# Reordering the first blocked-product pass, hoisting the rotary tables, and splitting the MLA output projection into an early half interleaved with the GLA output projection

A Trainium2 kernel in Tile, reviewed for correctness before it was run.

## The reference

~~~python
import math
import jax, jax.numpy as jnp
from jax import lax
import numpy as np
D_MODEL = 1024
BATCH = 1
SEQ = 1024
DEPTH = 1
CHUNK = 64
Q_BLOCK = 128
GLA_HEADS = 4
GLA_DK = 128
GLA_DV = 256
GLA_LOWRANK = 16
GLA_GATE_TEMP = 16.0
MLA_HEADS = 8
MLA_Q_LORA = 384
MLA_KV_LORA = 256
MLA_NOPE = 128
MLA_ROPE = 64
MLA_V = 128
ROPE_THETA = 10000.0
D_FF = ((8 * D_MODEL // 3 + 255) // 256) * 256
NORM_EPS = 1e-6
IN_SPLITS = (
    GLA_HEADS * GLA_DK,
    GLA_HEADS * GLA_DK,
    GLA_HEADS * GLA_DV,
    GLA_HEADS * GLA_DV,
    GLA_LOWRANK,
    MLA_Q_LORA,
    MLA_KV_LORA,
    MLA_ROPE,
)
D_IN = sum(IN_SPLITS)
GLA_WIDTH = GLA_HEADS * GLA_DV
MLA_WIDTH = MLA_HEADS * MLA_V
kernel_name = "hybrid_gla_mla_gated_sandwich_block"
def rms_norm(x, g):
    xf = x.astype(jnp.float32)
    y = xf * lax.rsqrt(jnp.mean(xf * xf, axis=-1, keepdims=True) + NORM_EPS)
    return (y * g.astype(jnp.float32)).astype(x.dtype)
def rope_tables(positions):
    inv_freq = 1.0 / (ROPE_THETA ** (jnp.arange(0, MLA_ROPE, 2, dtype=jnp.float32) / MLA_ROPE))
    ang = positions.astype(jnp.float32)[..., None] * inv_freq
    return jnp.cos(ang), jnp.sin(ang)
def apply_rope(x, cos, sin):
    half = x.shape[-1] // 2
    x1 = x[..., :half].astype(jnp.float32)
    x2 = x[..., half:].astype(jnp.float32)
    out = jnp.concatenate([x1 * cos - x2 * sin, x2 * cos + x1 * sin], axis=-1)
    return out.astype(x.dtype)
def gla_branch(h_q, h_k, h_v, h_g, h_a, w_a2, b_a2, gla_norm):
    B, S, _ = h_q.shape
    n_chunks = S // CHUNK
    f32 = jnp.float32
    q = h_q.reshape(B, S, GLA_HEADS, GLA_DK).astype(f32) * (GLA_DK ** -0.5)
    k = h_k.reshape(B, S, GLA_HEADS, GLA_DK).astype(f32)
    v = h_v.reshape(B, S, GLA_HEADS, GLA_DV).astype(f32)
    log_a = jax.nn.log_sigmoid((h_a @ w_a2 + b_a2).astype(f32)) / GLA_GATE_TEMP
    log_a = log_a.reshape(B, S, GLA_HEADS, GLA_DK)
    def to_chunks(t):
        return t.reshape(B, n_chunks, CHUNK, GLA_HEADS, t.shape[-1]).transpose(1, 0, 3, 2, 4)
    q, k, v, log_a = to_chunks(q), to_chunks(k), to_chunks(v), to_chunks(log_a)
    b = jnp.cumsum(log_a, axis=3)
    b_end = b[:, :, :, -1:, :]
    k_dec = k * jnp.exp(b_end - b)
    chunk_decay = jnp.exp(b_end[:, :, :, 0, :])
    def step(state, inp):
        qc, kc, vc, dc = inp
        state = dc[..., None] * state + jnp.einsum('bhck,bhcv->bhkv', kc, vc)
        out = jnp.einsum('bhck,bhkv->bhcv', qc, state)
        return state, out
    state0 = jnp.zeros((B, GLA_HEADS, GLA_DK, GLA_DV), f32)
    _, o = lax.scan(step, state0, (q, k_dec, v, chunk_decay))
    o = o.transpose(1, 0, 3, 2, 4).reshape(B, S, GLA_HEADS, GLA_DV)
    o = rms_norm(o, gla_norm)
    g = h_g.reshape(B, S, GLA_HEADS, GLA_DV).astype(f32)
    o = o * jax.nn.silu(g)
    return o.reshape(B, S, GLA_WIDTH).astype(h_q.dtype)
def mla_branch(c_q, c_kv, k_pe, cos, sin, q_norm, w_uq, kv_norm, w_ukv):
    B, S, _ = c_q.shape
    q = (rms_norm(c_q, q_norm) @ w_uq).reshape(B, S, MLA_HEADS, MLA_NOPE + MLA_ROPE)
    q_nope = q[..., :MLA_NOPE]
    q_pe = apply_rope(q[..., MLA_NOPE:], cos[:, :, None, :], sin[:, :, None, :])
    kv = (rms_norm(c_kv, kv_norm) @ w_ukv).reshape(B, S, MLA_HEADS, MLA_NOPE + MLA_V)
    k_nope = kv[..., :MLA_NOPE]
    v = kv[..., MLA_NOPE:]
    k_pe = apply_rope(k_pe, cos, sin)
    scale = (MLA_NOPE + MLA_ROPE) ** -0.5
    n_blocks = S // Q_BLOCK
    def blocks(t):
        return t.reshape(B, n_blocks, Q_BLOCK, MLA_HEADS, t.shape[-1]).transpose(1, 0, 2, 3, 4)
    key_chunk = jnp.arange(S) // CHUNK
    def attend(args):
        qn_b, qp_b, blk = args
        s = (jnp.einsum('bqhd,bkhd->bhqk', qn_b, k_nope)
             + jnp.einsum('bqhr,bkr->bhqk', qp_b, k_pe)).astype(jnp.float32) * scale
        q_chunk = (blk * Q_BLOCK + jnp.arange(Q_BLOCK)) // CHUNK
        mask = key_chunk[None, :] <= q_chunk[:, None]
        s = jnp.where(mask[None, None], s, -jnp.inf)
        p = jax.nn.softmax(s, axis=-1).astype(v.dtype)
        return jnp.einsum('bhqk,bkhd->bqhd', p, v)
    o = lax.map(attend, (blocks(q_nope), blocks(q_pe), jnp.arange(n_blocks)))
    return o.transpose(1, 0, 2, 3, 4).reshape(B, S, MLA_WIDTH)
def setup_inputs(seed: int = 0) -> dict:
    key = jax.random.key(seed)
    ks = jax.random.split(key, 24)
    f32 = jnp.float32
    def w(k, shape, fan_in):
        return jax.random.normal(k, shape, f32) * (fan_in ** -0.5)
    def gain(k, dim):
        return 1.0 + 0.02 * jax.random.normal(k, (DEPTH, dim), f32)
    x = jax.random.normal(ks[0], (BATCH, SEQ, D_MODEL), f32)
    offsets = jax.random.randint(ks[1], (BATCH, 1), 0, 4096, dtype=jnp.int32)
    positions = offsets + jnp.arange(SEQ, dtype=jnp.int32)[None, :]
    return {
        "x": x,
        "positions": positions,
        "pre_mix_norm": gain(ks[2], D_MODEL),
        "w_in": w(ks[3], (DEPTH, D_MODEL, D_IN), D_MODEL),
        "w_a2": w(ks[4], (DEPTH, GLA_LOWRANK, GLA_HEADS * GLA_DK), GLA_LOWRANK),
        "b_a2": 0.1 * jax.random.normal(ks[5], (DEPTH, GLA_HEADS * GLA_DK), f32),
        "gla_norm": gain(ks[6], GLA_DV),
        "w_o_gla": w(ks[7], (DEPTH, GLA_WIDTH, D_MODEL), GLA_WIDTH),
        "q_norm": gain(ks[8], MLA_Q_LORA),
        "w_uq": w(ks[9], (DEPTH, MLA_Q_LORA, MLA_HEADS * (MLA_NOPE + MLA_ROPE)), MLA_Q_LORA),
        "kv_norm": gain(ks[10], MLA_KV_LORA),
        "w_ukv": w(ks[11], (DEPTH, MLA_KV_LORA, MLA_HEADS * (MLA_NOPE + MLA_V)), MLA_KV_LORA),
        "w_o_mla": w(ks[12], (DEPTH, MLA_WIDTH, D_MODEL), MLA_WIDTH),
        "w_gate": w(ks[13], (DEPTH, D_MODEL, 2 * D_MODEL), D_MODEL),
        "b_gate": 0.02 * jax.random.normal(ks[14], (DEPTH, 2 * D_MODEL), f32),
        "w_out": w(ks[15], (DEPTH, D_MODEL, D_MODEL), D_MODEL),
        "post_mix_norm": gain(ks[16], D_MODEL),
        "pre_ffn_norm": gain(ks[17], D_MODEL),
        "w_ffn_gate": w(ks[18], (DEPTH, D_MODEL, D_FF), D_MODEL),
        "w_ffn_up": w(ks[19], (DEPTH, D_MODEL, D_FF), D_MODEL),
        "w_ffn_down": w(ks[20], (DEPTH, D_FF, D_MODEL), D_FF),
        "post_ffn_norm": gain(ks[21], D_MODEL),
    }
def reference(x, positions, pre_mix_norm, w_in, w_a2, b_a2, gla_norm, w_o_gla,
              q_norm, w_uq, kv_norm, w_ukv, w_o_mla, w_gate, b_gate, w_out,
              post_mix_norm, pre_ffn_norm, w_ffn_gate, w_ffn_up, w_ffn_down,
              post_ffn_norm):
    cos, sin = rope_tables(positions)
    split_points = list(np.cumsum(IN_SPLITS)[:-1])
    for l in range(DEPTH):
        h = rms_norm(x, pre_mix_norm[l])
        proj = h @ w_in[l]
        h_q, h_k, h_v, h_g, h_a, c_q, c_kv, k_pe = jnp.split(proj, split_points, axis=-1)
        y_a = gla_branch(h_q, h_k, h_v, h_g, h_a, w_a2[l], b_a2[l], gla_norm[l]) @ w_o_gla[l]
        y_b = mla_branch(c_q, c_kv, k_pe, cos, sin, q_norm[l], w_uq[l], kv_norm[l], w_ukv[l]) @ w_o_mla[l]
        gates = jax.nn.sigmoid(h @ w_gate[l] + b_gate[l])
        g_a, g_b = jnp.split(gates, 2, axis=-1)
        mixed = (g_a * y_a + g_b * y_b) @ w_out[l]
        x = x + rms_norm(mixed, post_mix_norm[l])
        h = rms_norm(x, pre_ffn_norm[l])
        f = (jax.nn.silu(h @ w_ffn_gate[l]) * (h @ w_ffn_up[l])) @ w_ffn_down[l]
        x = x + rms_norm(f, post_ffn_norm[l])
    return x
_drawn_inputs = setup_inputs
def setup_inputs(seed=0):
    import zlib
    import numpy as np
    out = dict(_drawn_inputs(seed))
    spreads = {}
    factors = {'gla_norm': 27.216,
     'q_norm': 8.0,
     'kv_norm': 8.0,
     'b_gate': 8.0,
     'post_mix_norm': 3.474,
     'pre_ffn_norm': 3.449,
     'post_ffn_norm': 16.398,
     'b_a2': 3.849}
    for name, (base, spread) in spreads.items():
        noise = np.random.default_rng([zlib.crc32(name.encode()), seed]).standard_normal(out[name].shape)
        drawn = base * np.exp(spread * noise) if base else spread * noise
        out[name] = __import__('jax').numpy.asarray(drawn.astype(out[name].dtype))
    for name, factor in factors.items():
        out[name] = (out[name] * factor).astype(out[name].dtype)
    return out
~~~

## The kernel before

This version passed the check below.

Parts that the change does not touch are left out, as marked.

~~~python
import math
from contextlib import ExitStack
import concourse.bass as bass
import concourse.tile as tile
from concourse import mybir
F32 = mybir.dt.float32
F32R = mybir.dt.float32r
I32 = mybir.dt.int32
AF = mybir.ActivationFunctionType
ALU = mybir.AluOpType
AX = mybir.AxisListType
PSUM = bass.MemoryType.PSUM
DRAM = bass.MemoryType.DRAM
P = 128
D = 1024
KD = D // P
S = 1024
NT = S // P
H2 = 512
HEADS_A = 4
DV = 256
HEADS_B = 8
CQ = 3
CKV = 2
NOPE = 128
ROPE = 64
DFF = 2816
KF = DFF // P
KH = KF // 2
EPS = 1e-6
MASKED = -3.0e38
INV_FREQ_BITS = [
# ... lines 33 to 37 left out
G_PRE, G_PM, G_PF, G_PO, G_Q, G_KV, G_GLA, G_BG, G_INV, G_ONE = 0, 8, 16, 24, 32, 35, 37, 39, 55, 56
G_N = 57
C_ID, C_ONES, C_REV, C_CH = 0, 128, 256, 384
C_N = 414
NU = 34
NH = 15
NRAW = 12
NW = 7
NPRE = 16
HPRE = 14
def body(tc, a, out):
# ... lines 49 to 51 left out
    cp = ctx.enter_context(tc.tile_pool(name="cp", bufs=1))
    sp = ctx.enter_context(tc.tile_pool(name="sp", bufs=1))
    pp = ctx.enter_context(tc.tile_pool(name="pp", bufs=1, space=PSUM))
    dp = ctx.enter_context(tc.tile_pool(name="dp", bufs=1, space=DRAM))
# ... lines 56 to 59 left out
    def U(shape, dt=F32, name="u"):
        return sp.tile(shape, dt, tag="u", name=nm(name), bufs=NU)
    def Hf(name="h", dt=F32, shape=(P, H2)):
        return sp.tile(list(shape), dt, tag="h", name=nm(name), bufs=NH)
    def A(shape=(P, 2, H2), name="pA"):
        return pp.tile(list(shape), F32, tag="A", name=nm(name), bufs=2)
    def B(shape=(P, H2), name="pB"):
        return pp.tile(list(shape), F32, tag="B", name=nm(name), bufs=4)
    def tiny(n, name="ty"):
        return sp.tile([P, n], F32, tag="tiny", name=nm(name), bufs=16)
# ... lines 70 to 78 left out
    def wraw(src):
        n = src.shape[-1]
        raw = sp.tile([P, H2], F32, tag="raw", name=nm("raw"), bufs=NRAW)[:, :n]
        dma(raw, src)
        return raw
    def wop(src):
        n = src.shape[-1]
        h = sp.tile([P, H2], F32R, tag="wh", name=nm("wh"), bufs=NW)[:, :n]
        l = sp.tile([P, H2], F32R, tag="wl", name=nm("wl"), bufs=NW)[:, :n]
        split(src, h, l)
        return h, l
    def wload(src, n=P):
        res = []
        w = src.shape[-1]
        for c in range(0, w, H2):
            e = min(w, c + H2)
            h, l = wop(wraw(src[:, c:e]))
            for k in range((e - c) // n):
                res.append((h[:, k * n:(k + 1) * n], l[:, k * n:(k + 1) * n]))
        return res
    def cols(t, sl):
        return t[0][:, sl], t[1][:, sl]
    def proj(o, w, acts, sl):
        for kt, t in enumerate(acts):
            mm3(o, w[kt], cols(t, sl), kt == 0, kt == len(acts) - 1)
    HS = [slice(0, 512), slice(512, 1024)]
    ALL = slice(0, H2)
    def run(gen, n=1):
        if gen is not None:
            for _ in range(n):
                if next(gen, None) is None:
                    return
    def finish(gen):
        for _ in gen:
            pass
    bg = []
    def back(n=1):
        while bg and n > 0:
            if next(bg[0], None) is None:
                bg.pop(0)
            else:
                n -= 1
    cst = cp.tile([P, C_N], F32, name="cst")
    gn = cp.tile([P, G_N], F32, name="gn")
# ... lines 123 to 125 left out
    mhalf = cp.tile([P, 1], F32, name="mhalf")
# ... lines 127 to 131 left out
    def norm(sq, dim, box, want_tok=None):
        pst = B(name="p_nrm1")
        sqs = sq if isinstance(sq, list) else [sq]
        for j in range(4):
            for i, s in enumerate(sqs):
                mm(pst[:, 2 * j:2 * j + 2], s[:, j * P:(j + 1) * P], ones[:, 0:2], i == 0, i == len(sqs) - 1)
        v = tiny(4)
        dve.tensor_scalar(v, pst[:, 0:8:2], 1.0 / dim, EPS, op0=ALU.mult, op1=ALU.add)
# ... lines 140 to 147 left out
        act.copy(rb, pb)
        box.append(rb)
    csD = dp.tile([2, 32, 1024], F32, name="csD")
    cnD = dp.tile([5, P, 1024], F32, name="cnD")
    kpD = dp.tile([2, P, 1024], F32, name="kpD")
    crD = dp.tile([5, 2, P, H2], F32, name="crD")
    krD = dp.tile([64, 1024], F32, name="krD")
    oD = dp.tile([8, P, 1024], F32, name="oD")
    gD = dp.tile([7, 4, P, H2], F32, name="gD")
    soD = dp.tile([4, 4, P, H2], F32, name="soD")
    gaD = dp.tile([8, P, 1024], F32, name="gaD")
    maD = dp.tile([8, P, 1024], F32, name="maD")
    mgD = dp.tile([2, 8, P, H2], F32, name="mgD")
    gbD = dp.tile([8, P, 1024], F32, name="gbD")
    omD = dp.tile([8, P, 1024], F32, name="omD")
    x1D = dp.tile([2, 8, P, H2], F32, name="x1D")
    p1D = dp.tile([2, 16, P, H2], F32, name="p1D")
    hnD = dp.tile([8, P, 1024], F32, name="hnD")
    fD = dp.tile([8, KH, P, H2], F32, name="fD")
    sD = dp.tile([4, 4, P, KH * P], F32, name="sD")
    def rotary():
        R = lambda: Hf("rr", F32, (P, 256))
        pos = Hf("pos", I32, (P, 256))
        dma(pos, a["pos"])
        MAGIC = 1.5 * 2 ** 23
        TWO_PI = 2 * math.pi
# ... lines 174 to 227 left out
        for q in range(4):
            dma(csD[0, :, q * 256:(q + 1) * 256], cosT[32 * q:32 * q + 32])
            dma(csD[1, :, q * 256:(q + 1) * 256], sinT[32 * q:32 * q + 32])
    bg.append(rotary())
    kps = [A(name="p_k"), A(name="p_k")] + [B(name="p_k") for _ in range(4)]
    kout = [kps[0][:, 0], kps[0][:, 1], kps[1][:, 0], kps[1][:, 1]] + kps[2:]
    xs, xg = [], []
    sq = U([P, 1024], name="sq")
    for kt in range(KD):
# ... lines 237 to 243 left out
        if kt == 0:
            dma(x[:, HS[1]], a["xT"][kt][:, HS[1]])
        for i, sl in enumerate(pieces):
            act.activation(h[:, sl], x[:, sl], AF.Copy, scale=g(G_PRE + kt))
            dve.scalar_tensor_tensor(l[:, sl], x[:, sl], g(G_PRE + kt), h[:, sl].bitcast(F32), op0=ALU.mult, op1=ALU.subtract)
# ... lines 249 to 254 left out
        else:
            s2 = U([P, 1024], name="s2")
            act.activation(s2, x, AF.Square)
            dve.tensor_tensor(sq, sq, s2, op=ALU.add)
        xs.append(x)
        xg.append((h, l))
        if kt == 0:
            dma(cst, a["cst"])
        else:
            back()
    rtok = cp.tile([P, NT], F32, name="rtok")
# ... lines 266 to 274 left out
    for kt in range(KD):
        for j in range(2):
            mm3(hps[:, j], wha[kt], cols(xg[kt], HS[j]), kt == 0, kt == KD - 1)
        if kt == 0:
            run(nrm[0])
            run(nrm[1])
        elif kt in (1, 3):
            run(nrm[0])
            run(nrm[1])
    back(10)
    hn = []
    for kt in range(KD):
        t = xs[kt]
        for j in range(2):
            dve.scalar_tensor_tensor(t[:, HS[j]], t[:, HS[j]], g(G_PRE + kt), rb[j], op0=ALU.mult, op1=ALU.mult)
        hn.append([])
        for j in range(2):
            hl = U([P, 2, H2], F32R, "hn")
            split(t[:, HS[j]], hl[:, 0], hl[:, 1])
            hn[kt].append((hl[:, 0], hl[:, 1]))
        dma(hnD[kt], t)
        if kt == 1:
# ... lines 297 to 311 left out
    rev = cp.tile([P, P + 30], F32R, name="rev")
    act.copy(rev, cst[:, C_REV:C_REV + P + 30])
    dec = cp.tile([P, HEADS_A, 2 * NT], F32, name="dec")
    def decays():
# ... lines 316 to 318 left out
        for t in range(NT + 1):
            if t < NT:
# ... lines 321 to 330 left out
                split(la, lh, ll)
            if prev is not None:
                u, (ph, pl) = t - 1, prev
                rv = B(name="p_rv")
# ... lines 335 to 352 left out
    def op4(srcs, name):
        res = []
        for s in srcs:
            hl = U([P, 2, H2], F32R, name)
            split(s, hl[:, 0], hl[:, 1])
            res.append((hl[:, 0], hl[:, 1]))
        return res
    def bprod(o, w, bop, first=True):
        h, l = w
        for k in range(4):
            ksl = slice(k * P, (k + 1) * P)
            mm3(o, (h[:, ksl], l[:, ksl]), bop[k], first and k == 0, k == 3, not first)
    def wino(ops, slot, groups, npre, par=0):
        kept = {}
        def prep(gi):
            wn, m0, m1, use = groups[gi]
            r = [[wraw(a[wn][m][:, i * H2:(i + 1) * H2]) for i in range(2)] for m in (m0, m1)]
            sa, sb = U([P, 2, H2], name="sa"), U([P, 2, H2], name="sb")
            d = dict(a11=r[0][0], a12=r[0][1], a22=r[1][1], s1=sa[:, 0], s2=sa[:, 1], s3=sb[:, 0], s4=sb[:, 1])
            if gi < npre:
                kept[gi] = Hf("p1")
                dma(kept[gi], p1D[slot, gi])
            if hasattr(use, "load"):
                for i in (1, 3, 2) if gi < npre else (0, 1, 3, 2):
                    use.load(i)
            dve.tensor_tensor(d["s1"], r[1][0], r[1][1], op=ALU.add)
            dve.tensor_tensor(d["s2"], d["s1"], r[0][0], op=ALU.subtract)
            dve.tensor_tensor(d["s3"], r[0][0], r[1][0], op=ALU.subtract)
            dve.tensor_tensor(d["s4"], r[0][1], d["s2"], op=ALU.subtract)
            return d
        pend = []
        def flush(depth):
            while len(pend) > depth:
                w, f = pend.pop(0)
                f(w)
        def task0(src, f):
            pend.append((wop(src), f))
            flush(2)
        def early1(gi):
            wn, m0, m1, use = groups[gi]
            r = [wraw(a[wn][m0][:, i * H2:(i + 1) * H2]) for i in range(2)]
            st = {}
            if hasattr(use, "load"):
                use.load(0)
            def f1(w):
                st["x"] = B(name="p_pre")
                bprod(st["x"], w, ops["b11"])
                p1 = Hf("p1")
                act.copy(p1, st["x"])
                dma(p1D[slot, gi], p1)
            def f2(w):
                bprod(st["x"], w, ops["b21"], False)
                use(0, st["x"])
            task0(r[0], f1)
            yield 1
            task0(r[1], f2)
            yield 1
        def full(gi, d, nxt, side):
            use = groups[gi][3]
            st = {}
            def banks():
                if (gi + par) % 2:
                    st["y"], st["z"], st["w"], st["x"] = [B(name="p_wb") for _ in range(4)]
                else:
                    q1, q2 = A(name="p_wa"), A(name="p_wa")
                    st["y"], st["z"], st["w"], st["x"] = q1[:, 0], q1[:, 1], q2[:, 0], q2[:, 1]
            def f1(w):
                banks()
                bprod(st["x"], w, ops["b11"])
                st["p1"] = Hf("p1")
                act.copy(st["p1"], st["x"])
            def f6(w):
                if gi < npre:
                    banks()
                    st["p1"] = kept.pop(gi)
                st["u2"], st["u3"] = Hf("u2"), Hf("u3")
                bprod(st["y"], w, ops["t2"])
                dve.tensor_tensor(st["u2"], st["y"], st["p1"], op=ALU.add)
            def f2(w):
                bprod(st["x"], w, ops["b21"], False)
                use(0, st["x"])
            def f7(w):
                bprod(st["y"], w, ops["t3"], False)
                dve.tensor_tensor(st["u3"], st["y"], st["p1"], op=ALU.add)
                if gi < npre:
                    c22()
            def f5(w):
                bprod(st["z"], w, ops["t1"])
                if gi >= npre:
                    c22()
            def c22():
                c = Hf("c22")
                dve.tensor_tensor(c, st["z"], st["u3"], op=ALU.add)
                use(3, c)
            def f4(w):
                bprod(st["w"], w, ops["t4"])
                dve.tensor_tensor(st["u3"], st["w"], st["u3"], op=ALU.add)
                use(2, st["u3"])
            def f3(w):
                bprod(st["z"], w, ops["b22"], False)
                dve.tensor_tensor(st["u2"], st["z"], st["u2"], op=ALU.add)
                use(1, st["u2"])
            res = None
            def task(src, f):
                task0(src, f)
                side(gi)
            if gi >= npre:
                task(d["a11"], f1)
            task(d["s2"], f6)
            if gi >= npre:
                task(d["a12"], f2)
            for n, f in ((("s3", f7), ("s1", f5)) if gi >= npre else (("s1", f5), ("s3", f7))):
                task(d[n], f)
            if nxt is not None:
                res = prep(nxt)
            task(d["a22"], f4)
            task(d["s4"], f3)
            return res
        def early():
            for gi in range(npre):
                yield from early1(gi)
            flush(0)
        def rest(side=lambda gi: None):
            d = prep(0)
            for gi in range(len(groups)):
                d = full(gi, d, gi + 1 if gi + 1 < len(groups) else None, side)
            flush(0)
        return early(), rest, lambda: flush(0)
    def t_ops(ops, b11, b12, b21, b22):
        t3 = Hf("t3")
        dve.tensor_tensor(t3, b22, b12, op=ALU.subtract)
        if len(ops["b22"]) < 4:
            ops["b22"] += op4([b22], "b22")
        yield 1
        dve.tensor_tensor(b12, b12, b11, op=ALU.subtract)
        dve.tensor_tensor(b22, b22, b12, op=ALU.subtract)
        ops["t2"] += op4([b22], "t2")
        ops["t3"] += op4([t3], "t3")
        ops["t1"] += op4([b12], "t1")
        dve.tensor_tensor(b21, b21, b22, op=ALU.subtract)
        ops["t4"] += op4([b21], "t4")
        yield 1
    def spilled_ops(ops, src):
        for p in range(4):
            blk = []
            for q, j in ((p, 0), (p, 1), (p + 4, 0), (p + 4, 1)):
                t = Hf("hb")
                dma(t, src[q][:, HS[j]])
                blk.append(t)
            yield 1
            yield from t_ops(ops, *blk)
    def load4(src):
        t = Hf("ld")
        dma(t, src)
        return op4([t], "ld")[0]
    def down_sums():
        for p in range(4):
            for c in range(0, KH * P, H2):
                e = min(KH * P, c + H2)
                a11, a12, a21, a22 = [wraw(a["wfd"][2 * p + i][:, k * KH * P + c:k * KH * P + e]) for i in range(2) for k in range(2)]
                yield 1
                dve.tensor_tensor(a22, a21, a22, op=ALU.add)
                dve.tensor_tensor(a21, a11, a21, op=ALU.subtract)
                dve.tensor_tensor(a11, a22, a11, op=ALU.subtract)
                dve.tensor_tensor(a12, a12, a11, op=ALU.subtract)
                for i, t in enumerate((a22, a11, a21, a12)):
                    dma(sD[i, p][:, c:e], t)
                yield 1
    def out_sums():
        for p in range(4):
# ... lines 523 to 527 left out
            dve.tensor_tensor(a12, a12, a11, op=ALU.subtract)
            for i, t in enumerate((a22, a11, a21, a12)):
                dma(soD[i, p], t)
            yield 1
    def latent_norm(i):
        m0, n, gcol = ((0, CQ, G_Q), (CQ, CKV, G_KV))[i]
        for j in range(2):
            ts = []
            for m in range(m0, m0 + n):
                t = Hf("cl")
                dma(t, crD[m, j])
                ts.append(t)
            yield 1
            for k, t in enumerate(ts):
                act.activation(t, t, AF.Square)
                if k:
# ... lines 544 to 548 left out
            for m in range(m0, m0 + n):
                t = Hf("cl")
                dma(t, crD[m, j])
                ts.append(t)
            yield 1
            for k, t in enumerate(ts):
                dve.scalar_tensor_tensor(t, t, g(gcol + k), box[0], op0=ALU.mult, op1=ALU.mult)
                dma(cnD[m0 + k][:, HS[j]], t)
# ... lines 557 to 564 left out
    for j in range(2):
        t = Hf("cr")
        act.copy(t, pss[1][:, j])
        dma(crD[2, j], t)
    run(dgen)
    def rot_tables():
        c = U([P, 1024], name="cos")
        s = U([P, 1024], name="sin")
# ... lines 573 to 577 left out
    def rotary_key():
        for j in range(2):
            cs = Hf("kc"), Hf("ks")
            for i in range(2):
                for q in range(2):
                    dma(cs[i][32 * q:32 * q + 32], csD[i][:, HS[j]])
            ct, st = cs
            kr = Hf("kr")[0:64]
            dma(kr, krD[:, HS[j]])
# ... lines 587 to 591 left out
            dve.tensor_tensor(tmp[0:64], kx[0:64], st[0:64], op=ALU.mult)
            dve.tensor_tensor(kr, kr, ct[0:64], op=ALU.mult)
            yield 1
            dve.tensor_tensor(kr, kr, tmp[0:64], op=ALU.add)
            kph, kpl = Hf("kph", F32R), Hf("kpl", F32R)
            split(kr, kph[0:64], kpl[0:64])
            for i, t in enumerate((kph, kpl)):
                for q in range(4):
                    src = slice(32 * (q // 2), 32 * (q // 2) + 32)
                    dma(kpD[i, 32 * q:32 * q + 32, HS[j]], t[src].bitcast(F32))
            yield 1
    bg.append(rotary_key())
    kdm = [[U([P, NT, P], F32R, "kdm") for _ in range(2)] for _ in range(2)]
    qm = [[U([P, NT, P], F32R, "qm") for _ in range(2)] for _ in range(2)]
# ... lines 606 to 610 left out
    QS = P ** -0.5
    def gla_scan(hd, vh):
# ... lines 613 to 663 left out
        for t in range(NT):
            nxt = kvp(t + 1) if t + 1 < NT else None
            r = out(t, *cur)
            yield 1
            if r is not None:
                if todo is not None:
                    tr(*todo)
                todo = (t, r)
            cur = nxt
        yield 1
        tr(*todo)
    def v_proj(hd, vh):
        wv = wload(a["wv"][hd], DV)
        for t4 in range(2):
            ps = A((P, 4, DV), "p_v")
            for tt in range(4):
                for kt in range(KD):
                    mm3(ps[:, tt], cols(hn[kt][t4], slice(tt * P, (tt + 1) * P)), wv[kt], kt == 0, kt == KD - 1)
                if tt == 3:
                    vh.append((U([P, 4, DV], F32R, "vh"), U([P, 4, DV], F32R, "vl")))
                    split(ps, *vh[t4])
                yield 1
# ... lines 686 to 736 left out
    hgroups += [("wg", m, m + 4, og_use(m, m + 4)) for m in range(4)]
    hpre, hrest, hflush = wino(hops, 0, hgroups, HPRE)
    q_evict(pss[0])
    vs = [[] for _ in range(HEADS_A)]
    for _ in v_proj(0, vs[0]):
        run(dgen)
    for _ in range(4):
        run(hpre)
        run(dgen)
    finish(dgen)
    hflush()
    ggen = spilled_ops(hops, hnD)
    def all_sums():
        yield from down_sums()
        yield from out_sums()
    sums = all_sums()
    for hd in range(HEADS_A):
        if hd:
            w = wload(a["wq"][hd])
            ps = A(name="p_q")
            for j in range(2):
                proj(ps[:, j], w, [t[j] for t in hn], ALL)
                finish(sgen)
                back()
            q_evict(ps)
        for e in range(2):
            rsl = slice(64 * e, 64 * e + 64)
            for t2 in range(4):
                tsl = slice(2 * t2, 2 * t2 + 2)
                split(kF[t2][rsl, :, hd * P:(hd + 1) * P], kdm[e][0][rsl, tsl], kdm[e][1][rsl, tsl])
        fill = v_proj(hd + 1, vs[hd + 1]) if hd + 1 < HEADS_A else hpre
        sgen = gla_scan(hd, vs[hd])
        for i in range(NT + 2):
            run(sgen)
            run(fill)
            if 1 <= i < 9:
                run(sums)
            if hd == HEADS_A - 1 and i >= 5:
                run(ggen)
        if hd + 1 < HEADS_A:
            finish(fill)
            back(2)
    back(100)
    for _ in hpre:
        finish(sgen)
        run(ggen)
    finish(ggen)
    lgen = [x for i in range(2) for x in [latent_norm(i)]]
    def side(gi):
        if gi >= 2 and gi % 2 == 0:
            while lgen and next(lgen[0], None) is None:
                lgen.pop(0)
    hrest(side)
    for x in lgen:
        finish(x)
    osets = []
    def out_set(n, res):
        for p in range(4):
            res.append(load4(gD[n, p]))
            yield 1
    oload = out_set(0, osets)
    def gla_out():
        def weights(n, p):
            if n in (0, 1, 5):
                return a["wog"][2 * p + (n == 5)][:, HS[n > 0]]
            return soD[{2: 1, 3: 2, 4: 0, 6: 3}[n], p]
        def use(p, i, src):
            m, j = 2 * p + i // 2, i % 2
            ga = Hf("ga")
            dma(ga, gaD[m][:, HS[j]])
            dve.tensor_tensor(ga, src, ga, op=ALU.mult)
            dma(maD[m][:, HS[j]], ga)
        def halves():
            t = [U([P, 2, H2], name="po") for _ in range(2)]
            return [t[p // 2][:, p % 2] for p in range(4)]
        finish(oload)
        nxt, osets[:] = list(osets), []
        x = [A(name="p_wog") for _ in range(2)]
        x = [x[p // 2][:, p % 2] for p in range(4)]
        for n in range(7):
            ops, nxt = nxt, []
            loader = out_set(n + 1, nxt) if n < 6 else iter(())
            if n == 0:
                p1 = halves()
            elif n == 2:
                y, u2 = [B(name="p_wog") for _ in range(4)], halves()
            bank = x if n in (0, 1, 4, 6) else y
            for p in range(4):
                w = wload(weights(n, p))
                for k in range(4):
                    mm3(bank[p], w[k], ops[k], n in (0, 2, 4, 5) and k == 0, k == 3, n in (1, 3, 6))
                run(loader)
                yield 1
                if n == 0:
                    act.copy(p1[p], x[p])
                elif n == 1:
                    use(p, 0, x[p])
                elif n == 2:
                    dve.tensor_tensor(u2[p], y[p], p1[p], op=ALU.add)
                elif n == 3:
                    dve.tensor_tensor(p1[p], y[p], p1[p], op=ALU.add)
                elif n == 4:
                    t = Hf("c22")
                    dve.tensor_tensor(t, x[p], p1[p], op=ALU.add)
                    use(p, 3, t)
                elif n == 5:
                    dve.tensor_tensor(p1[p], y[p], p1[p], op=ALU.add)
                    use(p, 2, p1[p])
                else:
                    dve.tensor_tensor(u2[p], x[p], u2[p], op=ALU.add)
                    use(p, 1, u2[p])
            finish(loader)
    cn = []
    for i in range(5):
        t = U([P, 1024], name="cnf")
        dma(t, cnD[i])
        h, l = U([P, 1024], F32R, "cnh"), U([P, 1024], F32R, "cnl")
        split(t, h, l)
        cn.append((h, l))
    kp = []
    for i in range(2):
        t = U([P, 1024], F32R, "kp")
        dma(t.bitcast(F32), kpD[i])
        kp.append(t)
    ct, st = rot_tables()
    SC = (NOPE + ROPE) ** -0.5
    qs, vv, qn, kn = {}, {}, {}, {}
    def pair_prep(pr):
        w = wload(a["wqp"][pr])
        q2 = [U([P, 1024], F32R, "qs") for _ in range(2)]
        for j in range(2):
            ps = B(name="p_qp")
            proj(ps, w, cn[:CQ], HS[j])
            tt, r = Hf("qt"), Hf("qr")
            dve.tensor_tensor(tt[0:64], ps[64:128], st[0:64, HS[j]], op=ALU.mult)
            dve.tensor_tensor(tt[64:128], ps[0:64], st[64:128, HS[j]], op=ALU.mult)
            dve.tensor_tensor(r, ps, ct[:, HS[j]], op=ALU.mult)
            dve.tensor_tensor(r, r, tt, op=ALU.add)
            ql = Hf("ql", F32R)
            act.copy(q2[0][:, HS[j]], r)
            dve.tensor_copy(q2[1][:, HS[j]], r)
            dve.tensor_tensor(ql, r, q2[0][:, HS[j]].bitcast(F32), op=ALU.subtract)
            for b in (0, 64):
                dma(q2[0][b + 32:b + 64, HS[j]].bitcast(F32), ql[b:b + 32].bitcast(F32))
                dma(q2[1][b:b + 32, HS[j]].bitcast(F32), ql[b + 32:b + 64].bitcast(F32))
            yield 1
        for hh in range(2):
            qs[2 * pr + hh] = q2[hh]
        yield from head_prep(2 * pr)
        w = wload(a["wv2"][pr], DV)
        v = [(U([P, 4, DV], F32R, "v2h"), U([P, 4, DV], F32R, "v2l")) for _ in range(2)]
        vv[pr] = v
        for t2 in range(4):
            ps = B((P, 2, DV), "p_v2")
            for i in range(2):
                t = 2 * t2 + i
                for kt in range(CKV):
                    mm3(ps[:, i], cols(cn[CQ + kt], slice(t * P, (t + 1) * P)), w[kt], kt == 0, kt == CKV - 1)
            isl = slice(2 * (t2 % 2), 2 * (t2 % 2) + 2)
            split(ps, v[t2 // 2][0][:, isl], v[t2 // 2][1][:, isl])
            yield 1
    def head_prep(hd):
        for name, d, c in (("wqn", qn, cn[:CQ]), ("wkn", kn, cn[CQ:])):
# ... lines 900 to 907 left out
    def qk(hd, blk):
        prs = []
        for i in (2 * blk, 2 * blk + 1):
# ... lines 911 to 916 left out
            for b in range(nb):
                o = ps[:, b, 0:cw]
                ksl = slice(b * cw, (b + 1) * cw)
                mm(o, qs[hd][:, qsl], kp[0][:, ksl], True, False)
                mm(o, qs[hd][:, qsl], kp[1][:, ksl], False, False)
                mm3(o, cols(qn[hd], qsl), cols(kn[hd], ksl), False, True)
            last = n - (nb - 1) * cw
# ... lines 924 to 932 left out
            dve.tensor_scalar(pf[:, 0:n], pf[:, 0:n], ri, None, op0=ALU.mult)
            prs.append(pf)
        return prs
    def pt(blk, prs):
        res = []
        for jp in range(blk + 1):
# ... lines 939 to 947 left out
            split(tp, th, tl)
            res.append((th, tl))
        return res
    def av(hd, blk, ptt):
# ... lines 952 to 960 left out
        dma(omD[hd][:, bsl], omf)
    finish(pair_prep(0))
    def prep_all():
        yield from head_prep(1)
        for pr in range(1, HEADS_B // 2):
            yield from pair_prep(pr)
            yield from head_prep(2 * pr + 1)
    mops = dict(b11=[], b21=[], b22=[], t1=[], t2=[], t3=[], t4=[])
    def half0_ops():
        for n, k0 in (("b11", 0), ("b21", 4)):
            for kt in range(k0, k0 + 4):
                mops[n].append(load4(omD[kt][:, HS[0]]))
                if kt % 2:
                    yield 1
    h0gen = half0_ops()
    mgen = spilled_ops(mops, omD)
    need = {}
    n = 0
    for hd in range(1, HEADS_B):
        n += 4 if hd % 2 else 2 + 4 + 4
        need[hd] = n
    total = n
    steps = [(hd, blk) for hd in range(HEADS_B) for blk in range(4)]
    gen = prep_all()
    done = 0
    pend = None
    for s, (hd, blk) in enumerate(steps):
        if blk == 0 and hd:
            run(gen, need[hd] - done)
            done = max(done, need[hd])
        cur = (hd, blk, qk(hd, blk))
        if pend is not None:
            ptt = pt(pend[1], pend[2])
        tgt = min(total, (s + 2) * total // (len(steps) - 3))
        lim = need.get(hd + 1, total)
        k = max(0, min(tgt, lim) - done)
        run(gen, k)
        done += k
        if pend is not None:
            av(pend[0], pend[1], ptt)
        pend = cur
        if hd == HEADS_B - 1:
            run(oload)
    def merge_use(m0, m1):
        def use(i, src):
            m, j = (m0, m1)[i // 2], i % 2
            gb = Hf("gb")
            dma(gb, gbD[m][:, HS[j]])
            ma = Hf("ma")
            dma(ma, maD[m][:, HS[j]])
            dve.tensor_tensor(gb, src, gb, op=ALU.mult)
            dve.tensor_tensor(gb, gb, ma, op=ALU.add)
            dma(mgD[j, m], gb)
        return use
    for i, _ in enumerate(gla_out()):
        if i == 1:
            ptt = pt(pend[1], pend[2])
        elif i == 2:
            av(pend[0], pend[1], ptt)
        elif i >= 6 and i % 2 == 0:
            run(h0gen)
            run(mgen)
        elif i >= 6:
            run(mgen)
    finish(h0gen)
    finish(mgen)
    _, rest, _ = wino(mops, 0, [("wom", m, m + 1, merge_use(m, m + 1)) for m in range(0, 8, 2)], 0, 1)
    rest()
    def half_out(j, wname, acts, sl, nk, filler=None, mid=None, ahead=False):
        raw = [U([P, 2, H2], name="raw") for _ in range(4)]
        sq = Hf("sq")
        bank = {}
        def part(m, k0):
            if k0 == 0:
                bank[m] = B(name="p_" + wname)
            w = wload(a[wname][m][:, k0 * P:(k0 + 4) * P])
            for kt in range(k0, k0 + 4):
                mm3(bank[m], w[kt - k0], cols(acts[kt], sl), kt == 0, kt == nk - 1)
            if mid is not None:
                run(mid)
        for m in range(8):
            for i in range(3) if m == 0 and ahead else (m,) if m > 2 or not ahead else ():
                part(i, 0)
            part(m, 4)
            ps = bank.pop(m)
            dst = raw[m // 2][:, m % 2]
            act.copy(dst, ps)
            if m == 0:
                act.activation(sq, ps, AF.Square)
            else:
                t = Hf()
                act.activation(t, ps, AF.Square)
                dve.tensor_tensor(sq, sq, t, op=ALU.add)
            if filler is not None:
                filler(m)
        return [raw[m // 2][:, m % 2] for m in range(8)], [sq]
    def load_x(j):
        t = [U([P, 2, H2], name="xr") for _ in range(4)]
        for m in range(8):
            dma(t[m // 2][:, m % 2], a["xT"][m][:, HS[j]])
        return [t[m // 2][:, m % 2] for m in range(8)]
    def pre_ffn(j, raw, sq, xr):
        yield 1
        yield 1
        box = []
# ... lines 1066 to 1089 left out
    mp1 = []
    r0, s0 = half_out(0, "wout", mp, ALL, KD, lambda m: mp1.append(load4(mgD[1, m])), None, True)
    b11, b21 = [], []
    def chain0():
        yield from pre_ffn(0, r0, s0, x0)
        for k in range(4):
            b11.extend(op4([r0[k]], "b11"))
        yield 1
        for k in range(4):
            b21.extend(op4([r0[4 + k]], "b21"))
        yield 1
    c0 = chain0()
    def mid0():
        while True:
            for n in (1, 2, 1):
                run(c0, n)
                yield 1
    r1, s1 = half_out(1, "wout", mp1, ALL, KD, None, mid0())
    finish(c0)
    x1 = load_x(1)
    fops = dict(b11=b11, b21=b21, b22=[], t1=[], t2=[], t3=[], t4=[])
    def ffn_ops():
        yield from pre_ffn(1, r1, s1, x1)
        for p in range(4):
            yield from t_ops(fops, r0[p], r1[p], r0[p + 4], r1[p + 4])
# ... lines 1115 to 1122 left out
    def up_of(mp_, pre):
        f = {}
        def load(i):
            if i == 1 and pre:
                f[0] = Hf("f12")
                dma(f[0], fD[7, mp_])
        def use(i, src):
            t = sg.pop((mp_, i))
            dve.tensor_tensor(t, src, t, op=ALU.mult)
            if i or pre:
                dma(fD[(7, 0, 5, 6)[i], mp_], t)
            if i or not pre:
                f[i] = t
            if i == 1:
# ... lines 1137 to 1147 left out
    for mp_ in range(KH):
        fgroups.append(("wfg", mp_, mp_ + KH, gate_of(mp_)))
        fgroups.append(("wfu", mp_, mp_ + KH, up_of(mp_, 2 * mp_ + 1 < NPRE)))
    def load_set(n, res):
        for k in range(KH):
            res.append(load4(fD[n, k]))
            yield 1
    early, rest, _ = wino(fops, 1, fgroups, NPRE)
    for _ in early:
        run(fgen)
    finish(fgen)
    nxt = []
    loader = load_set(0, nxt)
    cnt_side = [0]
    def side(gi):
        if gi == KF - 1:
            cnt_side[0] += 1
            if cnt_side[0] > 4:
                run(loader, 3)
    rest(side)
    H4 = H2 // 2
    QS4 = [slice(0, H4), slice(H4, H2)]
# ... lines 1170 to 1188 left out
    def prod(n, p, o, first, gens, sl=ALL):
        src = weights(n, p)
        for k0 in range(0, KH, 4):
            k1 = min(KH, k0 + 4)
            w = wload(src[:, k0 * P:k1 * P])
            for k in range(k0, k1):
                mm3(o[:, sl], w[k - k0], cols(ops[k], sl), first and k == 0, k == KH - 1, not first)
            for x in gens:
                run(x)
    def halves():
        t = [U([P, 2, H2], name="raw") for _ in range(2)]
        return [t[p // 2][:, p % 2] for p in range(4)]
    def square(box, src, sl=ALL):
        if not box:
            box.append(Hf("sq"))
            act.activation(box[0][:, sl], src, AF.Square)
        else:
# ... lines 1206 to 1209 left out
    ln0 = None
    finish(loader)
    for n in range(7):
        ops, nxt = nxt, []
        loader = load_set(n + 1, nxt) if n < 6 else iter(())
        if n == 0:
            xb = [A(name="p_wfd") for _ in range(2)]
            xb = [xb[p // 2][:, p % 2] for p in range(4)]
        elif n in (1, 3, 4):
            yb = [B(name="p_wfd") for _ in range(4)]
        bank = xb if n in (0, 6) else yb
        if n in (0, 1, 2, 3, 6):
            dst = halves()
        if n == 0:
            p1 = dst
        elif n == 1:
            u2 = dst
        elif n == 2:
            u3 = dst
        elif n == 6:
            c11 = dst
        for p in range(4 if n < 6 else 2):
            prod(n, p, bank[p], n in (0, 1, 3, 4), (loader, ln0))
            if n == 0:
                act.copy(p1[p], bank[p])
            elif n in (1, 2):
                dve.tensor_tensor(dst[p], bank[p], p1[p], op=ALU.add)
            elif n == 3:
                dve.tensor_tensor(dst[p], bank[p], u3[p], op=ALU.add)
                raw1[2 * p + 1] = dst[p]
                square(sq1, dst[p])
            elif n == 4:
                dve.tensor_tensor(u3[p], bank[p], u3[p], op=ALU.add)
                raw0[2 * p + 1] = u3[p]
                square(sq0, u3[p])
            elif n == 5:
                dve.tensor_tensor(u2[p], bank[p], u2[p], op=ALU.add)
                raw0[2 * p] = u2[p]
                square(sq0, u2[p])
            else:
                square(sq1, bank[p])
                act.copy(c11[p], bank[p])
                raw1[2 * p] = c11[p]
        finish(loader)
        if n == 5:
            ln0 = last_norm(0, raw0, sq0)
# ... lines 1256 to 1293 left out
    for q in range(2):
        last(2, q, (ln0, gen))
        t = last(3, q, (ln0, gen))
        if gen is not None:
            finish(gen)
        gen = finish4(q, QS4[q], t)
        finish(ln0)
    finish(gen)
    ctx.close()
def _blocks(w, cols=128):
# ... lines 1304 to 1306 left out
def layout(inputs):
# ... lines 1308 to 1328 left out
    o["wog"] = _blocks(f["w_o_gla"][0])
    o["wom"] = _blocks(f["w_o_mla"][0])
    o["wgate"] = _blocks(f["w_gate"][0])
    o["wout"] = _blocks(f["w_out"][0])
# ... lines 1333 to 1347 left out
    gn[:, G_INV] = np.tile(np.array(INV_FREQ_BITS, np.uint32).view(np.float32), 4)
# ... lines 1349 to 1358 left out
def kernel(**inputs):
# ... lines 1360 to 1364 left out
    for name, t in layout(inputs).items():
        arrays[f"in_{name}_dram"] = t
        aps[name] = nc.dram_tensor(f"in_{name}_dram", t.shape, mybir.dt.from_np(t.dtype), kind="ExternalInput").ap()
    out = nc.dram_tensor("out_0_dram", (8, 128, 1024), F32, kind="ExternalOutput").ap()
# ... lines 1369 to 1374 left out
~~~

## The change

The change gives `wino`'s `rest` an explicit group order, so that the output-gate groups run directly after the latent groups and the merge-gate groups run last. PSUM bank parity and the side work follow the position in that order. The rotary tables and the shared key operands are loaded during that pass, so attention can start without waiting for them. The MLA output projection now computes its first two products per group early, between steps 1 and 2 of the GLA output projection, and spills the partial product to DRAM as the other passes do.

~~~diff
--- before.py
+++ after.py
@@ -406,13 +406,13 @@
             task0(r[0], f1)
             yield 1
             task0(r[1], f2)
             yield 1
-        def full(gi, d, nxt, side):
+        def full(n, gi, d, nxt, side):
             use = groups[gi][3]
             st = {}
             def banks():
-                if (gi + par) % 2:
+                if (n + par) % 2:
                     st["y"], st["z"], st["w"], st["x"] = [B(name="p_wb") for _ in range(4)]
                 else:
                     q1, q2 = A(name="p_wa"), A(name="p_wa")
                     st["y"], st["z"], st["w"], st["x"] = q1[:, 0], q1[:, 1], q2[:, 0], q2[:, 1]
@@ -454,16 +454,16 @@
                 use(1, st["u2"])
             res = None
             def task(src, f):
                 task0(src, f)
-                side(gi)
+                side(n)
             if gi >= npre:
                 task(d["a11"], f1)
             task(d["s2"], f6)
             if gi >= npre:
                 task(d["a12"], f2)
-            for n, f in ((("s3", f7), ("s1", f5)) if gi >= npre else (("s1", f5), ("s3", f7))):
-                task(d[n], f)
+            for k, f in ((("s3", f7), ("s1", f5)) if gi >= npre else (("s1", f5), ("s3", f7))):
+                task(d[k], f)
             if nxt is not None:
                 res = prep(nxt)
             task(d["a22"], f4)
             task(d["s4"], f3)
@@ -471,12 +471,13 @@
         def early():
             for gi in range(npre):
                 yield from early1(gi)
             flush(0)
-        def rest(side=lambda gi: None):
-            d = prep(0)
-            for gi in range(len(groups)):
-                d = full(gi, d, gi + 1 if gi + 1 < len(groups) else None, side)
+        def rest(side=lambda n: None, order=None):
+            order = order or range(len(groups))
+            d = prep(order[0])
+            for n, gi in enumerate(order):
+                d = full(n, gi, d, order[n + 1] if n + 1 < len(groups) else None, side)
             flush(0)
         return early(), rest, lambda: flush(0)
     def t_ops(ops, b11, b12, b21, b22):
         t3 = Hf("t3")
@@ -785,9 +786,18 @@
     def side(gi):
         if gi >= 2 and gi % 2 == 0:
             while lgen and next(lgen[0], None) is None:
                 lgen.pop(0)
-    hrest(side)
+    def side2(n):
+        side(n)
+        if n == 10 and not tabs:
+            tabs.extend(rot_tables())
+            for i in range(2):
+                t = U([P, 1024], F32R, "kp")
+                dma(t.bitcast(F32), kpD[i])
+                kp.append(t)
+    tabs, kp = [], []
+    hrest(side2, [0, 1, 10, 11, 12, 13] + list(range(2, 10)))
     for x in lgen:
         finish(x)
     osets = []
     def out_set(n, res):
@@ -852,14 +862,9 @@
         dma(t, cnD[i])
         h, l = U([P, 1024], F32R, "cnh"), U([P, 1024], F32R, "cnl")
         split(t, h, l)
         cn.append((h, l))
-    kp = []
-    for i in range(2):
-        t = U([P, 1024], F32R, "kp")
-        dma(t.bitcast(F32), kpD[i])
-        kp.append(t)
-    ct, st = rot_tables()
+    ct, st = tabs
     SC = (NOPE + ROPE) ** -0.5
     qs, vv, qn, kn = {}, {}, {}, {}
     def pair_prep(pr):
         w = wload(a["wqp"][pr])
@@ -1011,21 +1016,25 @@
             dve.tensor_tensor(gb, src, gb, op=ALU.mult)
             dve.tensor_tensor(gb, gb, ma, op=ALU.add)
             dma(mgD[j, m], gb)
         return use
-    for i, _ in enumerate(gla_out()):
+    early, rest, mflush = wino(mops, 0, [("wom", m, m + 1, merge_use(m, m + 1)) for m in range(0, 8, 2)], 4, 1)
+    gout = gla_out()
+    for i in range(8):
+        run(gout)
         if i == 1:
             ptt = pt(pend[1], pend[2])
         elif i == 2:
             av(pend[0], pend[1], ptt)
-        elif i >= 6 and i % 2 == 0:
+        elif i > 3:
             run(h0gen)
+    for i, _ in enumerate(early):
+        run(mgen)
+    mflush()
+    for i, _ in enumerate(gout):
+        if i % 2:
             run(mgen)
-        elif i >= 6:
-            run(mgen)
-    finish(h0gen)
     finish(mgen)
-    _, rest, _ = wino(mops, 0, [("wom", m, m + 1, merge_use(m, m + 1)) for m in range(0, 8, 2)], 0, 1)
     rest()
     def half_out(j, wname, acts, sl, nk, filler=None, mid=None, ahead=False):
         raw = [U([P, 2, H2], name="raw") for _ in range(4)]
         sq = Hf("sq")
~~~

## The check

The check is the build for the chip, then a run in the instruction-level simulator with its race detector on. The run must end, and the outputs must be finite and agree with the reference within bounds. The ways it can end:

A. it passes
B. a data race: two accesses to the same memory (SBUF, PSUM or DRAM) that nothing orders, a PSUM bank conflict among them
C. a semaphore race: a wait that different increments can meet, or an increment or clear that is not ordered with a wait and can change what the wait sees
D. deadlock or hang: instructions wait on each other for ever, whether the build finds the cycle, the simulator stops, or the run times out
E. NaN or inf turns up in an output or on the way
F. wrong values: finite, but they differ from the reference by more than the check allows
G. a read of memory that was never written or still holds another tile's data, or an access out of bounds
H. the build refuses the kernel: no space, an operand or instruction that the hardware rules do not allow, or a check of the builder such as low-precision accumulation
I. the chip stops the program with an error

## The review, before the run

**Order of the merge reads against `maD` (least trusted).** With `npre` = 4, every "wom" group runs `early1`, whose `f2` calls `use(0, st["x"])`. `merge_use` then does `dma(ma, maD[m][:, HS[j]])` with m = m0 and j = 0. The four groups therefore read the left halves of `maD[0]`, `maD[2]`, `maD[4]` and `maD[6]`.

The only writer of these is `gla_out`, through `use(p, 0, x[p])` at n == 1, with `m = 2 * p + i // 2`. That call stands after the `yield 1` of its trip. The eviction of product (n, p) is therefore emitted by the next `run(gout)`.

The new loop calls `run(gout)` eight times:
- i = 0..3 emit the products (0,0)..(0,3).
- i = 4 emits the last n = 0 copy and the product (1,0).
- i = 5, 6, 7 emit `use(0,0)`, `use(1,0)`, `use(2,0)` and the products (1,1), (1,2), (1,3).

After eight calls, `use(3, 0, x[3])` has not been emitted. It needs the ninth call, which comes only in `for i, _ in enumerate(gout)`. Between the two stands `for i, _ in enumerate(early): run(mgen)`, which exhausts `early`, including its `flush(0)`. It advances only `mgen`, never `gout`.

Group 3 therefore emits the load of `maD[6][:, 0:512]` before any write to those bytes exists in the program. Automatic dependencies follow program order, so the later write is made to wait for this read, not the reverse. No race arises, but the read takes never-written DRAM, which the simulator fills with NaN.

The NaN passes through `dve.tensor_tensor(gb, gb, ma, op=ALU.add)` into `mgD[0, 6]`. That is an operand of every "wout" product for the first 512 tokens, so the RMS norm and the output follow. The old code had no such exposure, because `rest()` ran after `gla_out` was exhausted.

**Other early reads.** `gbD` is complete after `hrest`. `half0_ops` has four yields and runs at i = 4..7, so `b11` and `b21` hold four operands each. It starts after the last `av` at i = 2, so `omD` is written. Dropping `finish(h0gen)` is safe.

**`p1D` slot 0 reuse.** `hrest` reads entries 0..3 in its `prep` calls, long before the new writes. These are tracked DRAM accesses. Safe.

**PSUM.** `gla_out` holds both "A" slots (`x`, four banks). Early uses "B", whose four banks are free until `y` is first written at n == 2. Parity by `n` keeps consecutive groups alternating under the new order, and the side work stays on even positions. Safe.

**"u" slots, 34.** During `hrest` all 14 groups are pre-done, so `b11` and `b21` are dead. That leaves 20 operands, 4 for two `sa`/`sb` pairs and 4 for the tables and `kp`, which makes 28. In the later `gla_out` steps 20 mops operands plus 12 for `gla_out` make 32. Both fit.

**"h" slots, 15.** `latent_norm` now overlaps the output-gate groups, which hold more half tiles than the merge gates. The hidden bodies leave a small risk of a slot deadlock.

**Hoisted loads.** `rotary` and `rotary_key` are drained before `hrest`, so `csD` and `kpD` are written. The `tabs` guard runs the block once, at position 10. `side2` resolves `side` before its later redefinition.

**Group order.** The list has 14 distinct entries, and `kept`, `p1D` and `npre` are still indexed by `gi`. The renamed loop variable `k` no longer shadows `n`.

**Numerics.** The early and late split is the same algebra as the existing `npre` path.

The failure should appear as non-finite values. A simulator that names the unwritten read itself is the main alternative.

A 3%, B 2%, C 0.5%, D 4%, E 54%, F 4%, G 31%, H 1%, I 0.5%

Forecast: E

## The result

The version produced NaN or inf.

~~~text
NonfiniteError: maD_80 has 65536 nan elements, 100%
~~~

## The repair

A later version passed the same check. Against the failing version:

~~~diff
--- before.py
+++ after.py
@@ -830,37 +830,37 @@
                 p1 = halves()
             elif n == 2:
                 y, u2 = [B(name="p_wog") for _ in range(4)], halves()
             bank = x if n in (0, 1, 4, 6) else y
             for p in range(4):
                 w = wload(weights(n, p))
                 for k in range(4):
                     mm3(bank[p], w[k], ops[k], n in (0, 2, 4, 5) and k == 0, k == 3, n in (1, 3, 6))
                 run(loader)
-                yield 1
                 if n == 0:
                     act.copy(p1[p], x[p])
                 elif n == 1:
                     use(p, 0, x[p])
                 elif n == 2:
                     dve.tensor_tensor(u2[p], y[p], p1[p], op=ALU.add)
                 elif n == 3:
                     dve.tensor_tensor(p1[p], y[p], p1[p], op=ALU.add)
                 elif n == 4:
                     t = Hf("c22")
                     dve.tensor_tensor(t, x[p], p1[p], op=ALU.add)
                     use(p, 3, t)
                 elif n == 5:
                     dve.tensor_tensor(p1[p], y[p], p1[p], op=ALU.add)
                     use(p, 2, p1[p])
                 else:
                     dve.tensor_tensor(u2[p], x[p], u2[p], op=ALU.add)
                     use(p, 1, u2[p])
+                yield 1
             finish(loader)
     cn = []
     for i in range(5):
         t = U([P, 1024], name="cnf")
         dma(t, cnD[i])
         h, l = U([P, 1024], F32R, "cnh"), U([P, 1024], F32R, "cnl")
         split(t, h, l)
         cn.append((h, l))
     ct, st = tabs
~~~

## Which parts matter

Each of these was run through the same check:

- only the part of the repair at lines 858 to 858 (from `finish(loader)`) of the failing version: produced NaN or inf, as before

## Why

**The fault.** The last eviction of step n == 1 in `gla_out` is emitted after the read of the bytes it writes. In the failing version, `gla_out` emits a product, calls `run(loader)`, then stops at `yield 1`. The eviction of that product stands below the yield, so each `run(gout)` after the first emits the previous product's eviction and then the next product.

Counting the eight calls of `for i in range(8): run(gout)`:
- i = 0 emits product (0,0) and stops.
- i = 1..3 emit the copies for p = 0..2 and products (0,1), (0,2), (0,3).
- i = 4 emits the copy for p = 3, then product (1,0).
- i = 5, 6, 7 emit `use(0, 0, x[0])`, `use(1, 0, x[1])`, `use(2, 0, x[2])`, each followed by the next product, ending with (1,3).

`use(3, 0, x[3])` has not been emitted. With `m, j = 2 * p + i // 2, i % 2` it is the writer of `maD[6][:, HS[0]]`.

Next comes `for i, _ in enumerate(early): run(mgen)`. It drains `early`, including its `flush(0)`, without advancing `gout`. In `early1`, `f2` calls `use(0, st["x"])` for each of the four "wom" groups. `merge_use` then runs `dma(ma, maD[m][:, HS[j]])` with j = 0 and m = 0, 2, 4, 6. The first three loads have a writer emitted before them. The fourth, `maD[6][:, 0:512]`, has none. The write follows later, when the second loop resumes `gout`, and can only be ordered behind the read.

One such load is 128 × 512 = 65536 elements. This is the tool's "65536 nan elements, 100%": the whole half tile was unwritten, and the simulator fills unwritten memory with NaN. The message names `maD` itself, so the NaN was caught at the source of the load.

Before the change, `wino` for "wom" had `npre` = 0, and its `rest()` ran after `gla_out` was exhausted. No `maD` read could precede its write.

**The repair.** It moves `yield 1` from above the eviction chain to below it. Each `run(gout)` now emits a product and its own eviction. The eighth call emits product (1,3) and `use(3, 0, x[3])`, so all four left halves have writers before `early` starts. This restores the real order of write and read; it does not merely quiet the check. The repaired version passed.

Both halves of the move are needed:
- The partial run added only the lower yield and kept the upper one. With two stops per trip, eight calls end after the copy of (0,3). No `use` of step n == 1 is emitted, and all four loads lack a writer. That run again gave NaN or inf, which fits; its message is not printed.
- Removing only the upper yield (not run) would leave `gla_out` with no `yield` of its own, so it would not be a generator.

A ninth `run(gout)` (not run) would also emit the missing write. It would go on into n == 2 and write a "B" bank of `y` before `early` takes its own "B" tiles. The moved yield stops exactly at the end of step n == 1.

The reordered `hrest`, the parity by `n`, the hoisted `tabs` and `kp`, and the dropped `finish(h0gen)` have nothing to do with the fault. The repair leaves them alone and passes.

**Not settled.** The message does not give the index within `maD_80`. The size fits any of these half-tile loads, and the index 6 comes from the count above.

## On a chip

Yes, it would do harm: by the code, the load reads DRAM before this run has written it, and the later write is ordered behind it, so old bytes would enter `mgD[0, 6]` and from there the output. No page or run here shows what those bytes would be, so the result could be wrong finite values or NaN.

## The review in hindsight

The review was right in both the cause and the letter. The deciding step was the count of `run(gout)` calls against a yield that stands above the eviction: "After eight calls, `use(3, 0, x[3])` has not been emitted." It paired this with the four reads in `merge_use` and with the fact that the loop over `early` "advances only `mgen`, never `gout`". It also saw that automatic dependencies follow program order, so the missing order shows as an unwritten read and not as a race.

It expected the NaN to travel through `mgD[0, 6]` to the output. The tool named `maD` directly, which does not change the case. The remaining doubt, a slot deadlock in the "h" tag, did not appear in the repaired version, which keeps the same order of groups and passed.

## What to carry to other kernels

When a generator that used to be drained is stopped after a fixed number of steps, count what has been emitted at the stop, and what below the `yield` has not been. A yield between a product and its eviction leaves the last product's result unwritten at the stop, so N calls give N products but N − 1 evictions. When a consumer is moved forward, list each buffer it reads and find the emitted write of every index. Automatic dependencies cannot order a read behind a write that is emitted after it.
